# A change to a kernel

A Trainium2 kernel in raw Bass. Each change is traced through the code before it is run; then its result is given, and at the end why.

## The inputs

From the reference program:

~~~python
D_MODEL = 1024
BATCH = 1
SEQ = 512
DEPTH = 1
CHUNK = 64
N_LEFT_CHUNKS = 8
BAND = (N_LEFT_CHUNKS + 1) * CHUNK
A_HEADS = 8
A_HEAD_DIM = 64
A_WIDTH = A_HEADS * A_HEAD_DIM
REL_CLIP = 256
B_HEADS = 8
B_HEAD_DIM = 64
B_WIDTH = B_HEADS * B_HEAD_DIM
IDX_HEADS = 8
IDX_DIM = 32
TOPK_MAX = 256
Q_BLOCK = 128
ROPE_THETA = 500000.0
ROT_DIM_B = B_HEAD_DIM // 4
ROT_DIM_IDX = IDX_DIM // 4
EPS = 1e-6
NEG = -1e30
SPLIT_SIZES = (
    A_WIDTH, A_WIDTH, A_WIDTH, A_WIDTH,
    B_WIDTH, B_HEAD_DIM, B_HEAD_DIM, B_WIDTH,
    IDX_HEADS * IDX_DIM, IDX_DIM, IDX_HEADS,
    D_MODEL, D_MODEL,
)
IN_WIDTH = sum(SPLIT_SIZES)
DEPTH_2 = 2
N_MIXERS = 2
N_A_LAYERS = (DEPTH_2 + 1) // 2
N_B_LAYERS = DEPTH_2 // 2
HG_HEADS = 6
HG_KDIM = 128
HG_VDIM = 128
HG_CHUNK = 64
HG_F = HG_HEADS * HG_KDIM
HG_V = HG_HEADS * HG_VDIM
MLA_HEADS = 6
MLA_Q_LORA = 384
MLA_KV_LORA = 256
MLA_NOPE = 128
MLA_ROPE = 64
MLA_QK = MLA_NOPE + MLA_ROPE
MLA_VDIM = 128
ROPE_THETA_2 = 10000.0
MIX_W = 768
def setup_inputs(seed=0):
    out = dict(first_inputs(seed))
    for name, value in second_inputs(seed + 1).items():
        if name != "x":
            out[name + "_2"] = value
    return out
def setup_inputs(seed=0):
    import zlib
    import numpy as np
    out = dict(_drawn_inputs(seed))
    spreads = {}
    factors = {'norm_gain': 3.452,
     'b_merge': 8.0,
     'rel_bias': 5.569,
     'mix_norm_g_2': 3.402,
     'ffn_norm_g_2': 2.84,
     'mem_norm_g_2': 8.0,
     'mem_q_norm_g_2': 8.0,
     'mem_k_norm_g_2': 8.0,
     'conv_b_2': 2.913,
     'hg_lb_logits_2': 2.902,
     'hg_out_norm_g_2': 4.622,
     'mla_qa_norm_g_2': 8.0,
     'mla_kva_norm_g_2': 8.0,
     'mla_q_norm_g_2': 8.0,
     'mla_k_norm_g_2': 8.0}
    for name, (base, spread) in spreads.items():
        noise = np.random.default_rng([zlib.crc32(name.encode()), seed]).standard_normal(out[name].shape)
        drawn = base * np.exp(spread * noise) if base else spread * noise
        out[name] = __import__('jax').numpy.asarray(drawn.astype(out[name].dtype))
    for name, factor in factors.items():
        out[name] = (out[name] * factor).astype(out[name].dtype)
    return out
~~~

## The kernel

This version passes the check below. Parts that the changes do not touch are left out, as marked.

~~~python
from contextlib import ExitStack
import numpy as np
import concourse.bass as bass
from concourse import mybir
F32 = mybir.dt.float32
F32R = mybir.dt.float32r
I32 = mybir.dt.int32
I8 = mybir.dt.int8
ALU = mybir.AluOpType
ACT = mybir.ActivationFunctionType
P = 128
TOK = 512
NT = TOK // P
D = 1024
KD = D // P
CHUNK = 64
EPS = 1e-6
NEG = -1e30
TAKEN = -3e38
BARRED = -1e38
TOPK = 128
DH = 64
NHEAD = 8
IDXH = 8
IDXD = 32
MEM = 256
HG = 6
LEVELS = [64, 32, 16, 8, 4, 2, 1]
MLH = 6
FF = 22
RING = 4
SPLIT = 2
SLAB = 1024
COLS = {}
def _col(name, n):
    COLS[name] = (sum(c for _, c in COLS.values()), n)
# ... lines 37 to 41 left out
NCOL = sum(c for _, c in COLS.values())
class Job:
    def __init__(self, slabs, banks, kts, empties):
        self.slabs, self.banks, self.kts, self.empties = slabs, banks, kts, empties
        self.done = slabs[-1] + 1
# ... lines 47 to 49 left out
    def add(name, nslab, nbank, kts, who):
        nonlocal n, u
        jobs[name] = Job(list(range(n, n + nslab)), list(range(u, u + nbank)), kts, who)
        n += nslab
        u += nbank
        for _ in range(nbank):
            count[who] += 1
            emptied.append((who, count[who]))
# ... lines 58 to 90 left out
    def ffn(l):
        for k in range(KD):
            add(f"wo{l}{k}", 1, 1, KD, "dve")
        for k in range(FF):
            add(f"ua{l}_{k}", 1, 1, KD, "dve")
            add(f"ub{l}_{k}", 1, 1, KD, "dve")
        for k in range(KD):
            add(f"dn{l}{k}", 3, 1, FF, "dve")
# ... lines 99 to 114 left out
    ffn(1)
    return jobs, emptied, n
JOBS, EMPTIED, NSLAB = plan_stream()
XLB = {0: 0, 1: KD, 3: 3 * KD, 4: 4 * KD, 5: 5 * KD, 6: 6 * KD}
def plan_heads():
    plan, idx = {}, 0
    for names, parts in (([f"mk{l}{k}" for l in range(2) for k in range(2)], 1),
                         ([f"ho{h}" for h in range(HG)], 1), (["qm00", "qm01"], 1), (["cq"], 3), (["ckv"], 2),
                         (["qm10", "qm11"], 1), ([f"qn{h}" for h in range(MLH)], 2),
                         ([f"kn{h}" for h in range(MLH)], 2)):
        for name in names:
            plan[name] = (len(plan), list(range(idx, idx + parts)))
            idx += parts
    return plan
HEADS = plan_heads()
XTB = XLB
_t1 = 6.28125
_t2 = float(np.round((2 * np.pi - _t1) * 2 ** 20) / 2 ** 20)
TURN = (_t1, _t2, float(2 * np.pi - _t1 - _t2))
HALFTURN = 3.1415925
ROUND = 12582912.0
def build(nc, stream, xt_in, memt_in, pars, convp, consts, rope_tabs, toep, masks8, resets, cz_in, pos_in, out):
    with ExitStack() as ctx:
        BASE = 16512
        KB = 1024
        def at(name, shape, kb, dt=F32):
            return nc.alloc_sbuf_tensor_at(name, shape, dt, offset=BASE + int(kb * KB))
        def bank(name):
            return ctx.enter_context(nc.psum_tensor(name, [P, TOK], F32))
        def sem(name):
            return ctx.enter_context(nc.semaphore(name))
        X = at("X", [P, KD, TOK], 0)
        XH = at("XH", [P, KD, TOK], 16, F32R)
        XL = at("XL", [P, KD, TOK], 32, F32R)
        RAW = at("RAW", [P, RING, SLAB], 48)
        WH = at("WH", [P, SPLIT, SLAB], 64, F32R)
        WL = at("WL", [P, SPLIT, SLAB], 72, F32R)
        CONST = at("CONST", [P, 7, P], 80)
        IDENT, ONES, BONES, ROTB, ROTI, ROTM, CHB = (CONST[:, i, :] for i in range(7))
        CZ = at("CZ", [P, TOK], 84)
        PAR = at("PAR", [P, NCOL], 86)
        LBC = at("LBC", [P, 6 * HG], 87)
        CW = at("CW", [P, 2, FF, 8], 88)
        SB = at("SB", [P, 2, TOK], 90)
        PB = at("PB", [P, 3, TOK], 94)
        PT = at("PT", [P, 2, TOK], 100)
        SQ = at("SQ", [P, 2, TOK], 104)
        RS = at("RS", [P, TOK], 108)
        TMP = at("TMP", [P, 2, TOK], 110)
        ST = at("ST", [P, 32], 114)
        MX8 = at("MX8", [P, 8], 114.75)
        A0 = 115
        QA = at("QA", [P, 4, TOK], A0 + 0)
        KA = at("KA", [P, 4, TOK], A0 + 8)
        VA = at("VA", [P, NT, 512], A0 + 16)
        QB = at("QB", [P, 4, TOK], A0 + 24)
        GA = at("GA", [P, 4, TOK], A0 + 32)
        GB = at("GB", [P, 4, TOK], A0 + 40)
        TP = at("TP", [P, 2, 2, TOK], A0 + 48)
        IQ = at("IQ", [P, 2, TOK], A0 + 48)
        IK = at("IK", [P, TOK], A0 + 52)
        COSI = at("COSI", [P, TOK], A0 + 54)
        SINI = at("SINI", [P, TOK], A0 + 56)
        KBT = at("KBT", [P, TOK], A0 + 58)
        COSB = at("COSB", [P, TOK], A0 + 60)
        SINB = at("SINB", [P, TOK], A0 + 62)
        VB = at("VB", [P, NT, DH], A0 + 64)
        IW = at("IW", [P, NT, IDXH], A0 + 65)
        MB = at("MB", [P, 1152], A0 + 66)
        ZA = at("ZA", [P, KD, TOK], A0 + 71)
        YAH = at("YAH", [P, 4, TOK], A0 + 0, F32R)
        YAL = at("YAL", [P, 4, TOK], A0 + 8, F32R)
        YBL = at("YBL", [P, 4, TOK], A0 + 16, F32R)
        YBH = at("YBH", [P, 4, TOK], A0 + 24, F32R)
        MH = at("MH", [P, KD, TOK], A0 + 32, F32R)
        ML = at("ML", [P, KD, TOK], A0 + 48, F32R)
        MRAW = at("MRAW", [P, KD, MEM], A0 + 0)
        MKT = [at(f"MKT{l}", [P, 2, MEM], A0 + 84 + 4 * l) for l in range(2)]
        MVT = [at(f"MVT{l}", [P, 2, MEM], A0 + 86 + 4 * l) for l in range(2)]
        YH = at("YH", [P, KD, TOK], A0 + 0, F32R)
        YL = at("YL", [P, KD, TOK], A0 + 16, F32R)
        HK = at("HK", [P, HG, TOK], A0 + 0)
        HB = at("HB", [P, HG, TOK], A0 + 16)
        HQ = at("HQ", [P, HG, TOK], A0 + 32)
        HV = at("HV", [P, NT, HG * P], A0 + 44)
        HGT = at("HGT", [P, HG, TOK], A0 + 56)
        QM = at("QM", [P, 2, TOK], A0 + 68)
        MSK = at("MSK", [P, 8, P], A0 + 72, I8)
        MSKI = at("MSKI", [P, 8, P], A0 + 76, I32)
        AX = at("AX", [P, 6, P], A0 + 73)
        QX = at("QX", [P, TOK], A0 + 76)
        KX = at("KX", [P, TOK], A0 + 78)
        KX2 = at("KX2", [P, 3, P], A0 + 80)
        RESET = at("RESET", [P, TOK], A0 + 82)
        GH = at("GH", [P, FF, TOK], A0 + 0, F32R)
        GL = at("GL", [P, FF, TOK], A0 + 44, F32R)
        YH1 = at("YH1", [P, KD, TOK], A0 + 0, F32R)
        YL1 = at("YL1", [P, KD, TOK], A0 + 16, F32R)
        QN = at("QN", [P, MLH, TOK], A0 + 0)
        KN = at("KN", [P, MLH, TOK], A0 + 16)
        QR = at("QR", [P, 3, TOK], A0 + 32)
        KR = at("KR", [P, 3, TOK], A0 + 38)
        MV = at("MV", [P, NT, MLH * P], A0 + 44)
        CQH = at("CQH", [P, 3, TOK], A0 + 44, F32R)
        CQL = at("CQL", [P, 3, TOK], A0 + 50, F32R)
        QM1 = at("QM1", [P, 2, TOK], A0 + 56)
        CQ = at("CQ", [P, 3, TOK], A0 + 60)
        CKV = at("CKV", [P, 2, TOK], A0 + 66)
        KPE = at("KPE", [P, TOK], A0 + 70)
        CKH = at("CKH", [P, 2, TOK], A0 + 72, F32R)
        CKL = at("CKL", [P, 2, TOK], A0 + 76, F32R)
        COSM = at("COSM", [P, TOK], A0 + 80)
        SINM = at("SINM", [P, TOK], A0 + 82)
        POSI = at("POSI", [P, TOK], A0 + 84, I32)
        KPR = at("KPR", [P, TOK], A0 + 60)
        HALF = [slice(0, DH), slice(DH, P)]
        RH = [RS[:, :], SB[:, 1, :]]
        DB = [bank(f"DB{i}") for i in range(4)]
        SC = [bank(f"SC{i}") for i in range(2)]
        TB = bank("TB")
        OB = bank("OB")
        RB = [TB, OB]
        def col(name, i=0):
            c = COLS[name][0] + i
            return PAR[:, c:c + 1]
        raw_in = [sem(f"raw_in{i}") for i in range(RING)]
        turn_begun = sem("turn_begun")
        hi_done = sem("hi_done")
        lo_done = sem("lo_done")
        slab_used = sem("slab_used")
        act_emptied = sem("act_emptied")
        dve_emptied = sem("dve_emptied")
# ... lines 247 to 304 left out
        def steps_a():
            for p in range(4):
                for i in range(NT):
                    for e in range(2):
                        r = slice(DH * e, DH * e + DH)
                        w = P * (i + 1)
                        h = 2 * p + e
                        yield dict(qk=[(QA[r, p, P * i:P * i + P], KA[r, p, 0:w])], w=w,
                                   bias=TP[:, p % 2, e, TOK - w:TOK],
                                   v=[VA[:, s, DH * h:DH * h + DH] for s in range(i + 1)],
                                   o=OB[r, P * i:P * i + P], first=(i == 0 and e == 0), last=(i == NT - 1 and e == 1),
                                   kind="a", grp=p)
        def steps_b():
            for p in range(4):
                for i in range(NT):
                    for e in range(2):
                        r = slice(DH * e, DH * e + DH)
                        w = P * (i + 1)
                        off = {1: 0, 2: 256, 3: 640}.get(i, 0)
                        yield dict(qk=[(QB[r, p, P * i:P * i + P], KBT[r, 0:w])], w=w,
                                   bias=CHB if i == 0 else MB[:, off:off + w],
                                   v=[VB[:, s, :] for s in range(i + 1)],
                                   o=OB[r, P * i:P * i + P], first=(i == 0 and e == 0), last=(i == NT - 1 and e == 1),
                                   kind="b", grp=p)
        def steps_m(l):
            q = QM if l == 0 else QM1
            for p in range(2):
                for i in range(NT):
                    for e in range(2):
                        r = slice(DH * e, DH * e + DH)
                        h = 2 * p + e
                        yield dict(qk=[(q[r, p, P * i:P * i + P], MKT[l][r, p, :])], w=MEM,
                                   bias=CZ[:, 0:MEM],
                                   v=[MVT[l][:, s, DH * h:DH * h + DH] for s in range(2)],
                                   o=OB[r, P * i:P * i + P], first=(i == 0 and e == 0), last=(i == NT - 1 and e == 1),
                                   kind=f"m{l}", grp=p)
        def steps_l():
            for h in range(MLH):
                r = slice(DH * (h % 2), DH * (h % 2) + DH)
                for i in range(NT):
                    w = P * (i + 1)
                    yield dict(qk=[(QN[:, h, P * i:P * i + P], KN[:, h, 0:w]),
                                   (QR[r, h // 2, P * i:P * i + P], KR[r, h // 2, 0:w])], w=w,
                               bias=CZ[:, TOK - w:TOK],
                               v=[MV[:, s, P * h:P * h + P] for s in range(i + 1)],
                               o=OB[:, P * i:P * i + P], first=(i == 0), last=(i == NT - 1),
                               kind="l", grp=h)
        segments, g, grp = {}, 0, 0
        for name, it in (("ab", list(steps_a()) + list(steps_b())), ("m0", list(steps_m(0))),
                         ("l", list(steps_l())), ("m1", list(steps_m(1)))):
# ... lines 355 to 361 left out
        def _(sp):
            for j in range(RING):
                sp.dma_start(RAW[:, j, :], stream[j]).then_inc(raw_in[j], 16)
            with sp.Fori(1, NSLAB // RING) as it:
                for j in range(RING):
                    sp.wait_ge(lo_done, it * RING + (j - RING + 1))
                    sp.dma_start(RAW[:, j, :], stream[bass.ds(it * RING + j, 1)].rearrange("o p n -> (o p) n")
                                 ).then_inc(raw_in[j], 16)
            for n in range(NSLAB // RING * RING, NSLAB):
                sp.wait_ge(lo_done, n - RING + 1)
                sp.dma_start(RAW[:, n % RING, :], stream[n]).then_inc(raw_in[n % RING], 16)
            for m in range(KD):
                sp.wait_ge(dve_emptied, EMPTIED[JOBS[f"dn1{m}"].banks[0]][1])
                sp.dma_start(out[m], X[:, m, :]).then_inc(out_done, 16)
            sp.wait_ge(out_done, 16 * KD)
        @block.gpsimd
        def _(pool):
            def split(j, n, loop, used):
                s = j % SPLIT
                pool.wait_ge(raw_in[j], 16)
                if used is not None:
                    pool.wait_ge(slab_used, used)
                pool.wait_ge(raw_in[j], loop)
                if j == 0:
                    pool.sem_inc(turn_begun, 1)
                    pool.wait_ge(raw_in[j], 16)
                nc.gpsimd.tensor_copy(WH[:, s, :], RAW[:, j, :]).then_inc(hi_done, 1)
                pool.wait_ge(hi_done, n + 1)
                nc.gpsimd.tensor_tensor(WL[:, s, :], RAW[:, j, :], WH[:, s, :].bitcast(F32),
                                        ALU.subtract).then_inc(lo_done, 1)
            for j in range(RING):
                split(j, j, 16, j - SPLIT + 1 if j >= SPLIT else None)
            with pool.Fori(1, NSLAB // RING) as it:
                for j in range(RING):
                    split(j, it * RING + j, it * 16 + 16, it * RING + (j - SPLIT + 1))
            for n in range(NSLAB // RING * RING, NSLAB):
                split(n % RING, n, n // RING * 16 + 16, n - SPLIT + 1)
        @block.tensor
        def _(pe):
            mm = nc.tensor.matmul
            def wait_empty(u):
                if u >= 4:
                    who, c = EMPTIED[u - 4]
                    pe.wait_ge(act_emptied if who == "act" else dve_emptied, c)
            def feature_job(name, hi, lo, n=TOK, xready=None):
                job = JOBS[name]
                u = job.banks[0]
                wait_empty(u)
                o = DB[u % 4][:, 0:n]
                for k in range(job.kts):
                    sl = job.slabs[k // 8]
                    s, c = sl % SPLIT, slice(P * (k % 8), P * (k % 8) + P)
                    if k % 8 == 0:
                        pe.wait_ge(lo_done, sl + 1)
                    if xready is not None:
                        pe.wait_ge(xl_done, xready + k + 1)
                    mm(o, WH[:, s, c], hi(k), start=(k == 0), stop=False)
                    mm(o, WH[:, s, c], lo(k), start=False, stop=False)
                    last = mm(o, WL[:, s, c], hi(k), start=False, stop=(k == job.kts - 1))
                    if k % 8 == 7 or k == job.kts - 1:
                        last.then_inc(slab_used, 1)
            def token_job(name, hi, lo, n, tiles=NT, xready=None):
                job = JOBS[name]
# ... lines 425 to 427 left out
                for j, sl in enumerate(job.slabs):
                    pe.wait_ge(lo_done, sl + 1)
                    s = sl % SPLIT
                    for kk in range(per):
# ... lines 432 to 434 left out
                        for t in range(tiles):
# ... lines 436 to 439 left out
                            last = mm(o, hi(k)[:, ts], WL[:, s, c], start=False, stop=(k == job.kts - 1))
                    last.then_inc(slab_used, 1)
            def xh(k):
                return XH[:, k, :]
            def xl(k):
                return XL[:, k, :]
            def norm_sum(q, n=TOK):
                for k in range(KD):
                    pe.wait_ge(sq_done, KD * q + k + 1)
                    mm(SC[0][:, 0:n], ONES, SQ[:, k % 2, 0:n], start=(k == 0), stop=(k == KD - 1)).then_inc(ss_done, 1)
            def attention(seg):
                n = len(seg)
                for k in range(n + 3):
                    if k < n:
                        s = seg[k]
                        if s["g"] >= 2:
                            pe.wait_ge(bm_done, s["g"] - 1)
                        for a, (l, r) in enumerate(s["qk"]):
                            last = mm(SC[s["g"] % 2][:, 0:s["w"]], l, r, start=(a == 0), stop=(a == len(s["qk"]) - 1))
                        last.then_inc(qk_done, 1)
                    if 2 <= k < n + 2:
                        s = seg[k - 2]
                        pe.wait_ge(nrm_done, s["g"] + 1)
                        if s["g"]:
                            pe.wait_ge(pt_done, s["g"])
                        for t in range(s["w"] // P):
                            last = nc.tensor.transpose(TB[:, P * t:P * t + P], PB[:, s["g"] % 3, P * t:P * t + P], IDENT)
                        last.then_inc(tr_done, 1)
                    if 3 <= k < n + 3:
                        s = seg[k - 3]
                        pe.wait_ge(pt_done, s["g"] + 1)
                        if s["first"] and s["group"]:
                            pe.wait_ge(o_out, s["group"])
                        nv = s["w"] // P
                        for t in range(nv):
                            last = mm(s["o"], s["v"][t], PT[:, s["g"] % 2, P * t:P * t + P], start=(t == 0), stop=(t == nv - 1))
                        last.then_inc(pv_done, 1)
            def rotate(r, mat, src, ready):
                pe.wait_ge(*ready)
                if r >= 2:
                    pe.wait_ge(roped, r - 1)
                mm(RB[r % 2][:, :], mat, src, start=True, stop=True).then_inc(rot_done, 1)
            def emptied(name):
                return act_emptied, EMPTIED[JOBS[name].banks[-1]][1]
            def head_sum(name, mats, n, rows=(slice(0, P), slice(0, P), slice(0, P))):
                q, idxs = HEADS[name]
                if q >= 2:
                    pe.wait_ge(hs_std, q - 1)
                for a, idx in enumerate(idxs):
                    pe.wait_ge(hs_sq, idx + 1)
                    mm(SC[q % 2][:, 0:n], mats[a][rows[a], :], SQ[rows[a], idx % 2, 0:n], start=(a == 0),
                       stop=(a == len(idxs) - 1)).then_inc(hs_ss, 1)
# ... lines 492 to 603 left out
            def tail(l, hi, lo, ni):
                for k in range(KD):
                    feature_job(f"wo{l}{k}", hi, lo)
                pe.drain().then_inc(arena_free, 1)
                norm_sum(ni)
                ja = JOBS[f"ua{l}_0"]
                s0, u0 = ja.slabs[0], ja.banks[0]
                d0 = EMPTIED[u0 - 4][1]
                with pe.Fori(0, FF // 2) as it:
                    for j in range(4):
                        pe.wait_ge(dve_emptied, it * 4 + (d0 + j))
                        pe.wait_ge(lo_done, it * 4 + (s0 + j + 1))
                        s = (s0 + j) % SPLIT
                        for k in range(KD):
                            c = slice(P * k, P * k + P)
                            o = DB[(u0 + j) % 4][:, :]
                            if j == 0:
                                pe.wait_ge(xl_done, XLB[ni] + k + 1)
                            mm(o, WH[:, s, c], xh(k), start=(k == 0), stop=False)
                            mm(o, WH[:, s, c], xl(k), start=False, stop=False)
                            last = mm(o, WL[:, s, c], xh(k), start=False, stop=(k == KD - 1))
                        last.then_inc(slab_used, 1)
                pe.wait_ge(g_done, FF * (l + 1))
                jd = JOBS[f"dn{l}0"]
                s0, u0 = jd.slabs[0], jd.banks[0]
                d0 = EMPTIED[u0 - 4][1]
                with pe.Fori(0, KD // 4) as it:
                    for j in range(4):
                        pe.wait_ge(dve_emptied, it * 4 + (d0 + j))
                        o = DB[(u0 + j) % 4][:, :]
                        for k in range(FF):
                            sl = s0 + 3 * j + k // 8
                            s, c = sl % SPLIT, slice(P * (k % 8), P * (k % 8) + P)
                            if k % 8 == 0:
                                pe.wait_ge(lo_done, it * 12 + (sl + 1))
                            mm(o, WH[:, s, c], GH[:, k, :], start=(k == 0), stop=False)
                            mm(o, WH[:, s, c], GL[:, k, :], start=False, stop=False)
                            last = mm(o, WL[:, s, c], GH[:, k, :], start=False, stop=(k == FF - 1))
                            if k % 8 == 7 or k == FF - 1:
                                last.then_inc(slab_used, 1)
                pe.drain().then_inc(arena_free, 1)
            tail(0, lambda j: YH[:, j, :], lambda j: YL[:, j, :], 4)
# ... lines 646 to 677 left out
            pe.wait_ge(o_out, 18)
            tail(1, lambda j: YH1[:, j, :], lambda j: YL1[:, j, :], 6)
        @block.scalar
        def _(act):
            A = nc.scalar.activation
            def job_ready(name):
                act.wait_ge(slab_used, JOBS[name].done)
            def evac(name, dst, func=ACT.Copy, t=0, width=TOK, **kw):
                job_ready(name)
                A(dst, DB[JOBS[name].banks[t] % 4][:, 0:width], func, **kw).then_inc(act_emptied, 1)
            def norm(ni, src, ready, n=TOK, halves=((0, 0),)):
                for k in range(KD):
                    ready(k)
                    if k >= 2:
                        act.wait_ge(ss_done, KD * ni + k - 1)
                    A(SQ[:, k % 2, 0:n], src(k), ACT.Square).then_inc(sq_done, 1)
                act.wait_ge(ss_done, KD * ni + KD)
                if ni >= 3:
                    act.wait_ge(hs_done, {3: HEADS["mk11"], 4: HEADS["qm01"], 5: HEADS["qm01"], 6: HEADS["kn5"]}[ni][0] + 1)
                A(RS[:, 0:n], SC[0][:, 0:n], ACT.Sqrt, scale=1.0 / D, bias=col("eps")).then_inc(std_done, 1)
                for l, base in halves:
                    for k in range(KD):
                        act.wait_ge(xt_done, base + k + 1)
                        A(XH[:, k, n * l:n * l + n], TMP[:, k % 2, 0:n], ACT.Copy).then_inc(xh_done, 1)
            def head_square(idx, src, n=TOK, rows=slice(0, P)):
                if idx >= 2:
                    act.wait_ge(hs_ss, idx - 1)
                A(SQ[rows, idx % 2, 0:n], src, ACT.Square).then_inc(hs_sq, 1)
            def head_std(name, scale, eps, n=TOK):
                q, idxs = HEADS[name]
                act.wait_ge(hs_ss, idxs[-1] + 1)
                if q >= 2:
                    act.wait_ge(hs_done, q - 1)
                A(RH[q % 2][:, 0:n], SC[q % 2][:, 0:n], ACT.Sqrt, scale=scale, bias=col("eps", eps)).then_inc(hs_std, 1)
            def attention(seg, after=None):
                n = len(seg)
                for k in range(n + 2):
                    if k < n:
                        s = seg[k]
                        g = s["g"]
                        act.wait_ge(bm_done, g + 1)
                        if g >= 3:
                            act.wait_ge(tr_done, g - 2)
                        A(PB[:, g % 3, 0:s["w"]], SB[:, g % 2, 0:s["w"]], ACT.Exp, scale=-1.0,
                          bias=ST[:, g % 4:g % 4 + 1], accum_out=ST[:, 8 + g % 4:9 + g % 4]).then_inc(exp_done, 1)
                        if after is not None:
                            after(s)
                    if k >= 2:
                        s = seg[k - 2]
                        g = s["g"]
                        act.wait_ge(tr_done, g + 1)
                        if g >= 2:
                            act.wait_ge(pv_done, g - 1)
                        A(PT[:, g % 2, 0:s["w"]], TB[:, 0:s["w"]], ACT.Copy).then_inc(pt_done, 1)
            act.dma_start(PAR[:, :], pars).then_inc(consts_in, 16)
            act.dma_start(CONST[:, :, :], consts).then_inc(consts_in, 16)
# ... lines 734 to 736 left out
            act.dma_start(CW[:, :, :, :], convp).then_inc(consts_in, 16)
            for i, t in enumerate((COSI, SINI, COSB, SINB)):
                act.dma_start(t[:, :], rope_tabs[i]).then_inc(tabs_in, 16)
            act.wait_ge(lb_e, 1)
            A(LBC[:, 0:18], LBC[:, 0:18], ACT.Exp).then_inc(lb_e, 1)
            act.wait_ge(x_in, 16 * KD)
            act.wait_ge(consts_in, 16 * 4)
            norm(0, lambda k: X[:, k, :], lambda k: None)
            job_ready("vbiw")
            for t in range(NT):
                b = DB[JOBS["vbiw"].banks[t] % 4]
                A(VB[:, t, :], b[:, 0:DH], ACT.Copy)
                A(IW[:, t, :], b[:, DH:DH + IDXH], ACT.Copy, scale=float(IDXH ** -0.5 * IDXD ** -0.5)).then_inc(act_emptied, 1)
            evac("iq0", IQ[:, 0, :])
            evac("iq1", IQ[:, 1, :])
# ... lines 752 to 781 left out
            def next_bias(s):
                if s["kind"] == "a" and s["last"] and s["grp"] < 2:
                    act.dma_start(TP[:, s["grp"], :, :], toep[s["grp"] + 2]).then_inc(toep_in[s["grp"]], 16)
            attention(segments["ab"], next_bias)
            for k in range(KD):
                if k >= 2:
                    act.wait_ge(zb_used, k - 1)
                evac(f"zb{k}", SQ[:, k % 2, :], ACT.Sigmoid, bias=col("bm1", k))
            act.wait_ge(arena_free, 1)
            act.dma_start(MRAW[:, :, :], memt_in).then_inc(mem_in, 16)
            act.wait_ge(zb_used, KD)
            act.dma_start(MSKI[:, :, :], masks8).then_inc(hg_in, 16)
            act.dma_start(RESET[:, :], resets).then_inc(hg_in, 16)
            act.wait_ge(mem_in, 16)
            norm(1, lambda k: MRAW[:, k, :], lambda k: None, MEM, ((0, XTB[1]), (1, XTB[1] + KD)))
            norm(2, lambda k: X[:, k, :], lambda k: act.wait_ge(dve_emptied, EMPTIED[JOBS[f"o1_{k}"].banks[0]][1]),
                 halves=())
            for l in range(2):
                for k in range(2):
                    evac(f"mk{l}{k}", MKT[l][:, k, :], width=MEM)
# ... lines 802 to 804 left out
            for l in range(2):
                for k in range(2):
                    act.wait_ge(act_emptied, EMPTIED[JOBS[f"mk{l}{k}"].banks[0]][1])
                    head_square(HEADS[f"mk{l}{k}"][1][0], MKT[l][:, k, :], MEM)
                    head_std(f"mk{l}{k}", 1.0 / DH, 0, MEM)
            norm(3, lambda k: X[:, k, :], lambda k: act.wait_ge(x_new, k + 1), halves=((0, XTB[3]),))
            for k in range(HG):
                job_ready(f"hf{k}")
# ... lines 813 to 818 left out
            for k in range(HG):
                act.wait_ge(act_emptied, EMPTIED[JOBS[f"hf{k}"].banks[0]][1])
                A(HB[:, k, :], HB[:, k, :], ACT.Ln, scale=LBC[:, 30 + k:31 + k], bias=LBC[:, 24 + k:25 + k]).then_inc(hf_ln, 1)
            for k in range(2):
# ... lines 823 to 825 left out
            def head_out(h):
                act.wait_ge(ho_mm, h + 1)
                A(HQ[:, h, :], OB[:, :], ACT.Copy).then_inc(ho_out, 1)
            for h in range(HG):
                for l in range(7):
# ... lines 831 to 842 left out
            head_out(HG - 1)
            act.wait_ge(act_emptied, EMPTIED[JOBS["qm01"].banks[0]][1])
            for k in range(HG):
                A(HGT[:, k, :], HGT[:, k, :], ACT.Silu).then_inc(hg_silu, 1)
# ... lines 847 to 854 left out
            attention(segments["m0"])
            def tail(l, ni):
                norm(ni, lambda k: X[:, k, :],
                     lambda k: act.wait_ge(dve_emptied, EMPTIED[JOBS[f"wo{l}{k}"].banks[0]][1]), halves=((0, XTB[ni]),))
                ja = JOBS[f"ua{l}_0"]
                s0, u0, base = ja.slabs[0], ja.banks[0], FF * l
                with act.Fori(0, FF // 2) as it:
                    for jj in range(2):
                        act.wait_ge(cv_g, it * 2 + (base + 2 * l + jj + 1))
                        for e, dst in ((0, SB), (1, PB)):
                            j = 2 * jj + e
                            w = CW[:, l, bass.ds(it * 2 + jj, 1), :].rearrange("p o c -> p (o c)")
                            act.wait_ge(slab_used, it * 4 + (s0 + j + 1))
                            A(dst[:, jj, :], DB[(u0 + j) % 4][:, :], ACT.Identity, scale=w[:, 4 * e + 2:4 * e + 3],
                              bias=w[:, 4 * e + 3:4 * e + 4]).then_inc(cv_i, 1)
                        act.wait_ge(dve_emptied, it * 4 + (EMPTIED[u0 + 2 * jj][1]))
                        A(PT[:, jj, :], SB[:, jj, :], ACT.Silu).then_inc(cv_s, 1)
            tail(0, 4)
            act.wait_ge(arena_free, 4)
            act.dma_start(POSI[:, :], pos_in.partition_broadcast(P)).then_inc(pos_ready, 16)
            norm(5, lambda k: X[:, k, :], lambda k: act.wait_ge(dve_emptied, EMPTIED[JOBS[f"dn0{k}"].banks[0]][1]),
                 halves=((0, XTB[5]),))
            for k in range(3):
                evac(f"cq{k}", CQ[:, k, :])
            for k in range(3):
                act.wait_ge(act_emptied, EMPTIED[JOBS[f"cq{k}"].banks[0]][1])
                head_square(HEADS["cq"][1][k], CQ[:, k, :]) if k < 2 else None
            for k in range(2):
                evac(f"ckv{k}", CKV[:, k, :])
            head_square(HEADS["cq"][1][2], CQ[:, 2, :])
            head_std("cq", 1.0 / 384, 0)
            act.wait_ge(act_emptied, EMPTIED[JOBS["ckv1"].banks[0]][1])
            evac("kpe", KPE[:, :])
            for k in range(2):
                head_square(HEADS["ckv"][1][k], CKV[:, k, :])
            head_std("ckv", 1.0 / 256, 0)
            for k in range(2):
                evac(f"qm1{k}", QM1[:, k, :])
            act.wait_ge(act_emptied, EMPTIED[JOBS["qm11"].banks[0]][1])
            for k in range(2):
                head_square(HEADS[f"qm1{k}"][1][0], QM1[:, k, :])
# ... lines 896 to 904 left out
            for k in range(MLH):
                evac(f"ukn{k}", KN[:, k, :])
                q, idxs = HEADS[f"qn{k}"]
                act.wait_ge(act_emptied, EMPTIED[JOBS["uqr2"].banks[0]][1])
                head_square(idxs[0], QN[:, k, :])
                head_square(idxs[1], QR[HALF[k % 2], k // 2, :], rows=HALF[k % 2])
# ... lines 911 to 914 left out
            for k in range(MLH):
                q, idxs = HEADS[f"kn{k}"]
                act.wait_ge(act_emptied, EMPTIED[JOBS["ukn5"].banks[0]][1])
                head_square(idxs[0], KN[:, k, :])
                head_square(idxs[1], KPE[HALF[0], :], rows=HALF[0])
# ... lines 920 to 924 left out
        def _(dve):
            V = nc.vector
            chain = [0]
            def link(ins):
                chain[0] += 1
                ins.then_inc(dve_chain, 1)
                dve.wait_ge(dve_chain, chain[0])
            def norm(ni, srcs):
                dve.wait_ge(std_done, ni + 1)
                n = srcs[0][0].shape[-1]
                link(V.reciprocal(RS[:, 0:n], RS[:, 0:n]))
                base = XTB[ni]
                for a in range(len(srcs) + 1):
                    if a < len(srcs):
                        src, gain, _ = srcs[a]
                        if base + a >= 2:
                            dve.wait_ge(xl_done, base + a - 1)
                        V.scalar_tensor_tensor(TMP[:, a % 2, 0:n], src, gain, RS[:, 0:n], ALU.mult, ALU.mult).then_inc(xt_done, 1)
                    if a:
                        src, _, (k, c) = srcs[a - 1]
                        dve.wait_ge(xh_done, base + a)
                        V.tensor_tensor(XL[:, k, c], TMP[:, (a - 1) % 2, 0:n], XH[:, k, c].bitcast(F32),
                                        ALU.subtract).then_inc(xl_done, 1)
            def x_norm(ni, gain):
                norm(ni, [(X[:, k, :], col(gain, k), (k, slice(0, TOK))) for k in range(KD)])
            def split_out(hi, lo, src, signal=None):
                link(V.tensor_copy(hi, src))
                last = V.tensor_tensor(lo, src, hi.bitcast(F32), ALU.subtract)
                if signal is None:
                    link(last)
                else:
                    last.then_inc(signal, 1)
            def rope(r, x, cos, sin):
                dve.wait_ge(rot_done, r + 1)
                if r:
                    dve.wait_ge(roped, r)
                link(V.tensor_tensor(TMP[:, 0, :], RB[r % 2][:, :], sin, ALU.mult))
                link(V.tensor_tensor(x, x, cos, ALU.mult))
                V.tensor_tensor(x, x, TMP[:, 0, :], ALU.add).then_inc(roped, 1)
            def add_to_x(name, k):
                j = JOBS[name]
                dve.wait_ge(slab_used, j.done)
                V.tensor_tensor(X[:, k, :], X[:, k, :], DB[j.banks[0] % 4][:, :], ALU.add).then_inc(dve_emptied, 1)
            def head_root(name, n=TOK):
                q = HEADS[name][0]
                dve.wait_ge(hs_std, q + 1)
                link(V.reciprocal(RH[q % 2][:, 0:n], RH[q % 2][:, 0:n]))
                return RH[q % 2][:, 0:n]
            def group_out(s):
                dve.wait_ge(pv_done, s["g"] + 1)
                p = s["grp"]
                if s["kind"] in "ab":
                    gate, hi, lo = (GA, YAH, YAL) if s["kind"] == "a" else (GB, YBH, YBL)
                    link(V.tensor_tensor(TMP[:, 0, :], OB[:, :], gate[:, p, :], ALU.mult))
                    split_out(hi[:, p, :], lo[:, p, :], TMP[:, 0, :], o_out)
                else:
                    hi, lo, t = {"m0": (YH, YL, 6 + p), "m1": (YH1, YL1, 6 + p), "l": (YH1, YL1, p)}[s["kind"]]
                    split_out(hi[:, t, :], lo[:, t, :], OB[:, :], o_out)
            def attention(seg):
                n = len(seg)
                for k in range(n + 4):
                    if k < n:
                        s = seg[k]
                        g = s["g"]
                        if s["kind"] == "a" and s["first"]:
                            dve.wait_ge(toep_in[s["grp"] % 2], 16 * (1 + s["grp"] // 2))
                        dve.wait_ge(qk_done, g + 1)
                        if g >= 2:
                            dve.wait_ge(exp_done, g - 1)
                        V.tensor_tensor_reduce(out=SB[:, g % 2, 0:s["w"]], in0=SC[g % 2][:, 0:s["w"]], in1=s["bias"],
                                               scale=-1.0, scalar=3.0e38, op0=ALU.add, op1=ALU.min,
                                               accum_out=ST[:, g % 4:g % 4 + 1]).then_inc(bm_done, 1)
                    if 1 <= k <= n:
                        s = seg[k - 1]
                        g = s["g"]
                        dve.wait_ge(exp_done, g + 1)
                        link(V.reciprocal(ST[:, 16 + g % 4:17 + g % 4], ST[:, 8 + g % 4:9 + g % 4]))
                        V.tensor_scalar(PB[:, g % 3, 0:s["w"]], PB[:, g % 3, 0:s["w"]], ST[:, 16 + g % 4:17 + g % 4],
                                        None, ALU.mult).then_inc(nrm_done, 1)
                    if k >= 4 and seg[k - 4]["last"]:
                        group_out(seg[k - 4])
# ... lines 1006 to 1056 left out
            for k in range(KD):
                ja, jb = JOBS[f"pa{k}"], JOBS[f"pb{k}"]
                dve.wait_ge(slab_used, ja.done)
                V.tensor_tensor(TMP[:, 0, :], DB[ja.banks[0] % 4][:, :], ZA[:, k, :], ALU.mult).then_inc(dve_emptied, 1)
                dve.wait_ge(slab_used, jb.done)
                dve.wait_ge(act_emptied, EMPTIED[JOBS[f"zb{k}"].banks[0]][1])
                V.tensor_tensor(TMP[:, 1, :], DB[jb.banks[0] % 4][:, :], SQ[:, k % 2, :], ALU.mult).then_inc(dve_emptied, 1)
                dve.wait_ge(dve_emptied, EMPTIED[jb.banks[0]][1])
                link(V.tensor_tensor(TMP[:, 0, :], TMP[:, 0, :], TMP[:, 1, :], ALU.add))
                split_out(MH[:, k, :], ML[:, k, :], TMP[:, 0, :], zb_used)
# ... lines 1067 to 1091 left out
            link(V.tensor_copy(MSK[:, :, :], MSKI[:, :, :]))
            dve.wait_ge(act_emptied, EMPTIED[JOBS["hq5"].banks[0]][1])
            for h in range(HG):
                b, q_, k_ = HB[:, h, :], HQ[:, h, :], HK[:, h, :]
# ... lines 1096 to 1120 left out
                        def v(a):
                            return a.rearrange("p (n s m) -> p n s m", s=2, m=m)
# ... lines 1123 to 1172 left out
            attention(segments["m0"])
            def tail(l, ni, gain):
                for k in range(KD):
                    add_to_x(f"wo{l}{k}", k)
                dve.wait_ge(arena_free, {0: 3, 1: 6}[l])
                x_norm(ni, gain)
                ja = JOBS[f"ua{l}_0"]
                u0, base, c0 = ja.banks[0], FF * l, chain[0]
                d0 = EMPTIED[u0][1]
                V.drain().then_inc(cv_g, 2)
                with dve.Fori(0, FF // 2) as it:
                    for jj in range(2):
                        pair = it * 2 + (base + jj)
                        for e, dst in ((0, SB), (1, PB)):
                            j = 2 * jj + e
                            y, u = dst[:, jj, :], DB[(u0 + j) % 4]
                            w = CW[:, l, bass.ds(it * 2 + jj, 1), :].rearrange("p o c -> p (o c)")
                            dve.wait_ge(cv_i, it * 4 + (2 * base + j + 1))
                            V.scalar_tensor_tensor(y[:, 1:TOK], u[:, 0:TOK - 1], w[:, 4 * e + 1:4 * e + 2], y[:, 1:TOK],
                                                   ALU.mult, ALU.add).then_inc(dve_chain, 1)
                            dve.wait_ge(dve_chain, it * 6 + (c0 + 3 * jj + e + 1))
                            V.scalar_tensor_tensor(y[:, 2:TOK], u[:, 0:TOK - 2], w[:, 4 * e:4 * e + 1], y[:, 2:TOK],
                                                   ALU.mult, ALU.add).then_inc(dve_emptied, 1)
                        dve.wait_ge(dve_emptied, it * 4 + (d0 + 2 * jj + 1))
                        dve.wait_ge(cv_s, pair + 1)
                        V.tensor_tensor(TMP[:, jj, :], PT[:, jj, :], PB[:, jj, :], ALU.mult).then_inc(cv_g, 1)
                        dve.wait_ge(cv_g, pair + (2 * l + 3))
                        gh = GH[:, bass.ds(it * 2 + jj, 1), :].rearrange("p o n -> p (o n)")
                        gl = GL[:, bass.ds(it * 2 + jj, 1), :].rearrange("p o n -> p (o n)")
                        V.tensor_copy(gh, TMP[:, jj, :]).then_inc(dve_chain, 1)
                        dve.wait_ge(dve_chain, it * 6 + (c0 + 3 * jj + 3))
                        V.tensor_tensor(gl, TMP[:, jj, :], gh.bitcast(F32), ALU.subtract).then_inc(g_done, 1)
                chain[0] = c0 + 6 * (FF // 2)
                jd = JOBS[f"dn{l}0"]
                s0, u0 = jd.slabs[0], jd.banks[0]
                with dve.Fori(0, KD // 4) as it:
                    for j in range(4):
                        dve.wait_ge(slab_used, it * 12 + (s0 + 3 * j + 3))
                        x = X[:, bass.ds(it * 4 + j, 1), :].rearrange("p o n -> p (o n)")
                        V.tensor_tensor(x, x, DB[(u0 + j) % 4][:, :], ALU.add).then_inc(dve_emptied, 1)
            tail(0, 4, "ffn0")
            x_norm(5, "mix1")
# ... lines 1215 to 1236 left out
            dve.wait_ge(hs_done, HEADS["ckv"][0] + 1)
            dve.wait_ge(act_emptied, EMPTIED[JOBS["kpe"].banks[0]][1])
            V.tensor_scalar(KPR[:, :], KPE[:, :], col("kn", 1), None, ALU.mult).then_inc(gain_done, 1)
            for k in range(2):
# ... lines 1241 to 1260 left out
def host_layout(inputs):
# ... lines 1262 to 1266 left out
    stream = np.zeros((NSLAB, P, SLAB), np.float32)
    def tiles(w):
        return w.reshape(-1, P, w.shape[1]).transpose(1, 0, 2)
    def feature(name, w):
        t = tiles(w)
        for a, n in enumerate(JOBS[name].slabs):
            part = t[:, 8 * a:8 * a + 8, :]
            stream[n, :, :part.shape[1] * P] = part.reshape(P, -1)
    def token(name, w):
        t, slabs = tiles(w), JOBS[name].slabs
        per = t.shape[1] // len(slabs)
        for a, n in enumerate(slabs):
            part = t[:, per * a:per * a + per, :]
            stream[n, :, :per * w.shape[1]] = part.reshape(P, -1)
    def c(w, k):
        return w[:, P * k:P * k + P]
# ... lines 1283 to 1329 left out
    def cols(v):
        return v.reshape(-1, P).T
# ... lines 1332 to 1334 left out
    for name, v in (("norm_gain", cols(f["norm_gain"][0])), ("final_gain", cols(f["final_norm_gain"])),
# ... lines 1336 to 1339 left out
                    ("mq0", cols(np.tile(f["mem_q_norm_g_2"][0], 2))), ("mq1", cols(np.tile(f["mem_q_norm_g_2"][1], 2))),
                    ("mk0", cols(np.tile(f["mem_k_norm_g_2"][0], 2))), ("mk1", cols(np.tile(f["mem_k_norm_g_2"][1], 2))),
# ... lines 1342 to 1345 left out
                    ("inv", cols(np.tile(inv_m, 4))),
                    ("eps", np.tile(np.array([EPS, DH * EPS, 192 * EPS], np.float32), (P, 1)))):
# ... lines 1348 to 1354 left out
    def rotation(head, rot):
        m, half = np.zeros((P, P), np.float32), rot // 2
        for b in range(0, P, head):
            for j in range(half):
                m[b + half + j, b + j] = -1.0
                m[b + j, b + half + j] = 1.0
        return m
# ... lines 1362 to 1366 left out
    def rope_table(head, rot):
        half = rot // 2
        inv = (np.float32(500000.0) ** (-np.arange(half, dtype=np.float32) / np.float32(half))).astype(np.float32)
        ang = (np.arange(TOK, dtype=np.float32)[None, :] * inv[:, None]).astype(np.float64)
        c_, s_ = np.ones((P, TOK), np.float32), np.zeros((P, TOK), np.float32)
        for b in range(0, P, head):
            for a in range(2):
                c_[b + half * a:b + half * a + half] = np.cos(ang)
                s_[b + half * a:b + half * a + half] = np.sin(ang)
        return c_, s_
# ... lines 1377 to 1384 left out
    resets = np.tile((np.arange(TOK) % P != 0).astype(np.float32), (P, 1))
# ... lines 1386 to 1388 left out
    return dict(stream=stream, xt=xt, memt=memt, pars=pars, convp=convp, consts=consts, rope=rope_tabs,
                toep=toep, masks8=masks8, resets=resets, cz=cz, pos=f["positions_2"][0].astype(np.int32))
def kernel(**inputs):
# ... lines 1392 to 1395 left out
    for name, a in host_layout(inputs).items():
        a = np.ascontiguousarray(a)
        arrays[f"in_{name}_dram"] = a
        args.append(nc.dram_tensor(f"in_{name}_dram", a.shape, mybir.dt.from_np(a.dtype), kind="ExternalInput").ap())
    out = nc.dram_tensor("out_dram", (KD, P, TOK), F32, kind="ExternalOutput").ap()
# ... lines 1401 to 1405 left out
~~~

## The check

Each version is built for the chip and then run in the instruction-level simulator with its race detector on. The run must end, and the outputs must be finite and agree with the reference within bounds. A version can fail by a data race, a semaphore race, a deadlock, NaN or inf, wrong values, a read of memory that it has not written, or a refusal by the build. The simulator fills memory that was never written with NaN and refuses most reads of bytes that still belong to an earlier tile. The race detector takes semaphore waits and drains, with what follows from them, as order. Queue order serves between TensorE's matmuls and transposes, except in the row-tile case below; on another engine it does not order a compute instruction's write after an earlier compute instruction's read, whatever the distance. It also counts as data races, when nothing orders them, two engines on one PSUM bank and 32-partition quadrant, reads included; two matmuls from different row tiles of one tiling mode into one bank and quadrant; and two Pool instructions in which different Q7 cores both read or both write the same 16 partitions, the cores being counted from each operand's start partition. A wait on an engine's compute instruction covers its earlier compute instructions. Most reads of SBUF or PSUM bytes last written under another tensor's name are refused, padding included.

## Change 1, to the kernel above

~~~diff
--- before.py
+++ after.py
@@ -115,6 +115,7 @@
     ffn(1)
     return jobs, emptied, n
 JOBS, EMPTIED, NSLAB = plan_stream()
+NSLAB = -(-(NSLAB + SPLIT) // RING) * RING
 XLB = {0: 0, 1: KD, 3: 3 * KD, 4: 4 * KD, 5: 5 * KD, 6: 6 * KD}
 def plan_heads():
     plan, idx = {}, 0
@@ -238,7 +239,6 @@
             c = COLS[name][0] + i
             return PAR[:, c:c + 1]
         raw_in = [sem(f"raw_in{i}") for i in range(RING)]
-        turn_begun = sem("turn_begun")
         hi_done = sem("hi_done")
         lo_done = sem("lo_done")
         slab_used = sem("slab_used")
@@ -367,35 +367,20 @@
                     sp.wait_ge(lo_done, it * RING + (j - RING + 1))
                     sp.dma_start(RAW[:, j, :], stream[bass.ds(it * RING + j, 1)].rearrange("o p n -> (o p) n")
                                  ).then_inc(raw_in[j], 16)
-            for n in range(NSLAB // RING * RING, NSLAB):
-                sp.wait_ge(lo_done, n - RING + 1)
-                sp.dma_start(RAW[:, n % RING, :], stream[n]).then_inc(raw_in[n % RING], 16)
             for m in range(KD):
                 sp.wait_ge(dve_emptied, EMPTIED[JOBS[f"dn1{m}"].banks[0]][1])
                 sp.dma_start(out[m], X[:, m, :]).then_inc(out_done, 16)
             sp.wait_ge(out_done, 16 * KD)
         @block.gpsimd
         def _(pool):
-            def split(j, n, loop, used):
+            def low(j, n):
                 s = j % SPLIT
-                pool.wait_ge(raw_in[j], 16)
-                if used is not None:
-                    pool.wait_ge(slab_used, used)
-                pool.wait_ge(raw_in[j], loop)
-                if j == 0:
-                    pool.sem_inc(turn_begun, 1)
-                    pool.wait_ge(raw_in[j], 16)
-                nc.gpsimd.tensor_copy(WH[:, s, :], RAW[:, j, :]).then_inc(hi_done, 1)
                 pool.wait_ge(hi_done, n + 1)
                 nc.gpsimd.tensor_tensor(WL[:, s, :], RAW[:, j, :], WH[:, s, :].bitcast(F32),
                                         ALU.subtract).then_inc(lo_done, 1)
-            for j in range(RING):
-                split(j, j, 16, j - SPLIT + 1 if j >= SPLIT else None)
-            with pool.Fori(1, NSLAB // RING) as it:
+            with pool.Fori(0, NSLAB // RING) as it:
                 for j in range(RING):
-                    split(j, it * RING + j, it * 16 + 16, it * RING + (j - SPLIT + 1))
-            for n in range(NSLAB // RING * RING, NSLAB):
-                split(n % RING, n, n // RING * 16 + 16, n - SPLIT + 1)
+                    low(j, it * RING + j)
         @block.tensor
         def _(pe):
             mm = nc.tensor.matmul
@@ -443,8 +428,8 @@
                 return XH[:, k, :]
             def xl(k):
                 return XL[:, k, :]
-            def norm_sum(q, n=TOK):
-                for k in range(KD):
+            def norm_sum(q, n=TOK, only=None):
+                for k in range(KD) if only is None else [only]:
                     pe.wait_ge(sq_done, KD * q + k + 1)
                     mm(SC[0][:, 0:n], ONES, SQ[:, k % 2, 0:n], start=(k == 0), stop=(k == KD - 1)).then_inc(ss_done, 1)
             def attention(seg):
@@ -604,8 +589,10 @@
             def tail(l, hi, lo, ni):
                 for k in range(KD):
                     feature_job(f"wo{l}{k}", hi, lo)
+                    if k:
+                        norm_sum(ni, only=k - 1)
                 pe.drain().then_inc(arena_free, 1)
-                norm_sum(ni)
+                norm_sum(ni, only=KD - 1)
                 ja = JOBS[f"ua{l}_0"]
                 s0, u0 = ja.slabs[0], ja.banks[0]
                 d0 = EMPTIED[u0 - 4][1]
@@ -680,7 +667,18 @@
         @block.scalar
         def _(act):
             A = nc.scalar.activation
+            split_next = [0]
+            def high(n, turn=0, turns=0):
+                if n >= SPLIT:
+                    act.wait_ge(slab_used, turn * turns + (n - SPLIT + 1))
+                act.wait_ge(raw_in[n % RING], turn * (16 * turns // RING) + 16 * (n // RING + 1))
+                A(WH[:, n % SPLIT, :], RAW[:, n % RING, :], ACT.Copy).then_inc(hi_done, 1)
+            def split_past(name):
+                while split_next[0] < JOBS[name].done + SPLIT:
+                    high(split_next[0])
+                    split_next[0] += 1
             def job_ready(name):
+                split_past(name)
                 act.wait_ge(slab_used, JOBS[name].done)
             def evac(name, dst, func=ACT.Copy, t=0, width=TOK, **kw):
                 job_ready(name)
@@ -697,6 +695,8 @@
                 A(RS[:, 0:n], SC[0][:, 0:n], ACT.Sqrt, scale=1.0 / D, bias=col("eps")).then_inc(std_done, 1)
                 for l, base in halves:
                     for k in range(KD):
+                        if ni == 1 and k % 4 == 3:
+                            split_past(f"o1_{2 + 2 * l + k // 4}")
                         act.wait_ge(xt_done, base + k + 1)
                         A(XH[:, k, n * l:n * l + n], TMP[:, k % 2, 0:n], ACT.Copy).then_inc(xh_done, 1)
             def head_square(idx, src, n=TOK, rows=slice(0, P)):
@@ -737,6 +737,9 @@
             act.dma_start(CW[:, :, :, :], convp).then_inc(consts_in, 16)
             for i, t in enumerate((COSI, SINI, COSB, SINB)):
                 act.dma_start(t[:, :], rope_tabs[i]).then_inc(tabs_in, 16)
+            for n in range(SPLIT):
+                high(n)
+            split_next[0] = SPLIT
             act.wait_ge(lb_e, 1)
             A(LBC[:, 0:18], LBC[:, 0:18], ACT.Exp).then_inc(lb_e, 1)
             act.wait_ge(x_in, 16 * KD)
@@ -787,15 +790,20 @@
                 if k >= 2:
                     act.wait_ge(zb_used, k - 1)
                 evac(f"zb{k}", SQ[:, k % 2, :], ACT.Sigmoid, bias=col("bm1", k))
+                split_past(f"pb{k}")
             act.wait_ge(arena_free, 1)
             act.dma_start(MRAW[:, :, :], memt_in).then_inc(mem_in, 16)
             act.wait_ge(zb_used, KD)
             act.dma_start(MSKI[:, :, :], masks8).then_inc(hg_in, 16)
             act.dma_start(RESET[:, :], resets).then_inc(hg_in, 16)
             act.wait_ge(mem_in, 16)
+            split_past("o1_0")
+            split_past("o1_1")
             norm(1, lambda k: MRAW[:, k, :], lambda k: None, MEM, ((0, XTB[1]), (1, XTB[1] + KD)))
-            norm(2, lambda k: X[:, k, :], lambda k: act.wait_ge(dve_emptied, EMPTIED[JOBS[f"o1_{k}"].banks[0]][1]),
-                 halves=())
+            def added(name):
+                split_past(name)
+                act.wait_ge(dve_emptied, EMPTIED[JOBS[name].banks[0]][1])
+            norm(2, lambda k: X[:, k, :], lambda k: added(f"o1_{k}"), halves=())
             for l in range(2):
                 for k in range(2):
                     evac(f"mk{l}{k}", MKT[l][:, k, :], width=MEM)
@@ -855,7 +863,7 @@
             attention(segments["m0"])
             def tail(l, ni):
                 norm(ni, lambda k: X[:, k, :],
-                     lambda k: act.wait_ge(dve_emptied, EMPTIED[JOBS[f"wo{l}{k}"].banks[0]][1]), halves=((0, XTB[ni]),))
+                     lambda k: added(f"wo{l}{k}"), halves=((0, XTB[ni]),))
                 ja = JOBS[f"ua{l}_0"]
                 s0, u0, base = ja.slabs[0], ja.banks[0], FF * l
                 with act.Fori(0, FF // 2) as it:
@@ -864,11 +872,17 @@
                         for e, dst in ((0, SB), (1, PB)):
                             j = 2 * jj + e
                             w = CW[:, l, bass.ds(it * 2 + jj, 1), :].rearrange("p o c -> p (o c)")
+                            high(s0 + j + SPLIT, it, 4)
                             act.wait_ge(slab_used, it * 4 + (s0 + j + 1))
                             A(dst[:, jj, :], DB[(u0 + j) % 4][:, :], ACT.Identity, scale=w[:, 4 * e + 2:4 * e + 3],
                               bias=w[:, 4 * e + 3:4 * e + 4]).then_inc(cv_i, 1)
                         act.wait_ge(dve_emptied, it * 4 + (EMPTIED[u0 + 2 * jj][1]))
                         A(PT[:, jj, :], SB[:, jj, :], ACT.Silu).then_inc(cv_s, 1)
+                s0 = JOBS[f"dn{l}0"].slabs[0]
+                with act.Fori(0, KD // 4) as it:
+                    for j in range(12):
+                        high(s0 + j + SPLIT, it, 12)
+                split_next[0] = s0 + 3 * KD + SPLIT
             tail(0, 4)
             act.wait_ge(arena_free, 4)
             act.dma_start(POSI[:, :], pos_in.partition_broadcast(P)).then_inc(pos_ready, 16)
~~~

### Trace

1. Hunks in order.
 - `NSLAB` is padded to a multiple of `RING` after `SPLIT` is added.
 - `turn_begun` goes.
 - SP loses its remainder loop.
 - Pool loses the `tensor_copy` into `WH` and its `raw_in` and `slab_used` waits. It keeps the subtract into `WL`, over all `NSLAB // RING` turns.
 - `norm_sum` gains `only`, and the PE `tail` interleaves it with the `wo` jobs (bank SC[0]).
 - ACT gains `high`, `split_past` and `split_next`; `job_ready` calls `split_past`.
 - `split_past` calls are added in `norm` for ni=1, after `zb`, and before norm 1. `added` serves norm 2 and the tail.
 - The two tail loops on ACT gain `high(..., it, 4)` and `high(..., it, 12)`.

2. Operands of the new ACT copy. It reads `RAW` in F32 and writes `WH` in F32R, both in SBUF, with `ACT.Copy`. `XH` is also F32R and is filled by the same kind of ACT copy. The residual is taken from the written `WH`, so hi plus lo still rebuilds the weight. The operands are legal.

3. Is `WH`/`WL` reuse ordered now that Pool waits only on `hi_done`? Take slab 6 (slot 0).
 - ACT waits `slab_used` >= 6-2+1 = 5, so slabs 0 to 4 have been used by PE. PE used slab 4 after `lo_done` >= 5, so Pool's read of `WH` slot 0 for slab 4 is finished too. ACT may write.
 - Pool waits `hi_done` >= 7, and ACT's increment 7 follows that `slab_used` wait, so `WL` slot 0 is free as well.
 - PE reads after `lo_done` >= 7, which covers ACT's write through Pool's wait.
 - The chain closes on the printed waits.

4. Is `RAW` safe? For slab 6 (slot 2) ACT waits `raw_in[2]` >= 16*(1+1) = 32. Pool reads the slot behind `hi_done`. SP refills slot 2 with slab 10 only at `lo_done` >= 7, which follows both reads. A slot has one DMA in flight, and the next increment is issued only after the previous wait has passed. The Trainium skill's DMA page warns about two in-flight DMAs sharing one semaphore; here each slot has its own and the waits are for full multiples of 16. No semaphore race here.

5. The loop formulas of `high`. With `turns=4`, the `raw_in` step is 16*4//4 = 16 and the `slab_used` step is 4. With `turns=12` they are 48 and 12. Slots `n % RING` and `n % SPLIT` are fixed because 4 and 12 are multiples of both. In trip 0 with j=0, `high(s0+2)` waits `slab_used` >= s0+1, the same value as the next line's wait. In trip 10 with j=3, slab s0+45 is split. The `dn` loop starts at s0+44+2 = s0+46: no gap, no repeat. It ends at s0_dn+25, and `split_next` becomes s0_dn+26. This agrees.

6. Does `job_ready` now wait for more than before? `split_past(name)` ends with `high(done+1)`, which waits `slab_used` >= `done`. That is the value `job_ready` itself waits for. A hang can still arise where ACT waits on something that needs a slab not yet split.

7. The tail. At `ready(k)`, ACT splits until `wo_k` is used, then waits for DVE's add, then writes SQ for k>=2 after `ss_done` >= 8*ni+k-1. PE runs wo_0, wo_1, sum 0, wo_2, sum 1, and so on.
 - For k=2: ACT needs wo_2 used, and PE reaches it after sum 0, which needs sq 0, already issued. Then sq 2 needs sum 0, already done.
 - For k=7: wo_7 follows sum 5; sq 7 needs sum 5; then sum 7 comes after the drain.
 - No cycle. With the old whole `norm_sum` after wo_7, sq 2 would have blocked the slabs; the interleave removes that.
 - SC[0] is a different bank from DB, so its `start` clears nothing of the `wo` groups. Its first write waits on `sq_done`, which follows DVE's `wo_0` add and so DVE's attention reads of SC.

8. The FFN loops. Before `ua`, `split_next` stands at s0+2, so slabs s0 and s0+1 are ready. PE's first `ua` trip waits `xl_done`; ACT provides `xh_done` in `norm` before the loop. In `dn`, PE waits `g_done`, for which ACT has issued every Identity and Silu by then; ACT then blocks only on PE and on `raw_in`. Closed.

9. The `zb` loop. `evac(zb_k)` waits `zb_used` >= k-1, which needs pa and pb of k-2; `split_past(pb{k-2})` has already run. pb_k's use by PE needs only DVE-emptied or earlier ACT-emptied banks under either plausible order, though the order itself is in left-out `plan_stream`.

10. Norms 1 and 2. `split_past("o1_1")` needs PE to use o1_1 before norm 1's squares, and leaves o1_2 and o1_3 split. PE must then reach `norm_sum(1)` before o1_4. Calls inside the XH loop reach o1_5, which splits o1_6 and o1_7 as well. That is just what norm 2 needs, since its sq 2 waits for a `norm_sum(2)` that may follow all eight o1 jobs. Use of o1_4 needs the bank of o1_0 emptied by DVE, so DVE's add of o1_0 must come before the end of its norm 1. PE's and DVE's placement there is left out and stays open; the names chosen fit an interleaved order.

11. Does Pool's last turn get its `hi_done`? ACT makes old NSLAB + 2 copies, as dn1 is last. Pool waits up to the padded count. These agree only if old NSLAB is 2 modulo 4; otherwise Pool waits for ever. Estimate:
 - 24 for the six 512-wide projections, 5 for vbiw, kb, iq, ik; 16 for za, zb; 16 for pa, pb; 8 for o1; 8 for mk, mv: 77.
 - hf, hq and the gate 18, hv 6 or 8, qm0 2, first FFN 8+44+24 = 76: 179 or 181.
 - cq, ckv, kpe, qm1 8; uqn, uqr, ukn 15; uv 2; second FFN 76: 280 or 282.
 - Two 384-column hv halves hold two k-tiles per slab: 4 slabs each, 8 in all, giving 282 and 284 = 282+2 exactly. A 512+256 cut gives 6 and a hang. `plan_stream` is partly left out, so the verdict cannot rest on either.

12. Padded slabs: `stream` is zeros of size NSLAB, so their loads are defined. For the last, `high` waits `slab_used` equal to every real slab, which PE reaches. No PE read of them follows.

13. Weighing. No data race or semaphore race appears in the new handoff; values are unchanged. The riskiest new access is ACT's write of `WH` over a slot that PE and Pool read, closed by `act.wait_ge(slab_used, turn * turns + (n - SPLIT + 1))`. The remaining danger is a hang, from the padded count or from the o1/norm 1 order, both in left-out lines; the printed pacing fits an order that runs. The forecast is a pass, with a deadlock as the alternative.

Verdict before the run: it passes the check (chance of passing: 70 in 100).

### Result

The version passed the check.

## Why change 1 passed

A near version deadlocked:

~~~text
DeadlockException: Deadlock detected!
simulate(): machine quiescent with 45 timeline(s) still parked — deadlock:
  core 0 I-11007: parked on SemWait { wait: SyncWait { sync_type: semaphore, id: 106, ant_name: Some("slab_used"), wait_mode: sem_ge_imm, wait_value: Some(111), wait_reg: None }, receive_overhead_ns: 7 }
  core 0 I-12048: parked on SemWait { wait: SyncWait { sync_type: semaphore, id: 105, ant_name: Some("lo_done"), wait_mode: sem_ge_reg, wait_value: None, wait_reg: Some("SP_tmp_165") }, receive_overhead_ns: 0 }
[cut]
~~~

From that version to this one:

~~~diff
--- before.py
+++ after.py
@@ -429,6 +429,6 @@
             def xl(k):
                 return XL[:, k, :]
-            def norm_sum(q, n=TOK):
-                for k in range(KD):
+            def norm_sum(q, n=TOK, only=None):
+                for k in range(KD) if only is None else [only]:
                     pe.wait_ge(sq_done, KD * q + k + 1)
                     mm(SC[0][:, 0:n], ONES, SQ[:, k % 2, 0:n], start=(k == 0), stop=(k == KD - 1)).then_inc(ss_done, 1)
@@ -590,6 +590,8 @@
                 for k in range(KD):
                     feature_job(f"wo{l}{k}", hi, lo)
+                    if k:
+                        norm_sum(ni, only=k - 1)
                 pe.drain().then_inc(arena_free, 1)
-                norm_sum(ni)
+                norm_sum(ni, only=KD - 1)
                 ja = JOBS[f"ua{l}_0"]
                 s0, u0 = ja.slabs[0], ja.banks[0]
~~~

ACT now makes every `WH` slab, so each ACT wait must be met using slabs already split. The place that decides here is the norm inside `tail`. `added(f"wo{l}{k}")` splits only two slabs past `wo_k`, and from k=2 `norm` waits `act.wait_ge(ss_done, KD * ni + k - 1)`. The line `norm_sum(ni, only=k - 1)` inside PE's `wo` loop gives that count between jobs: sum 0 comes before `wo_2`.

In the near version `norm_sum(ni)` stood after all eight `wo` jobs. At k=2 ACT has split up to `wo_4` and parks on `ss_done`. PE then lacks the slab for `wo_5` and never reaches its sums. The parked wait `slab_used` >= 111 is likely DVE's `add_to_x` for `wo_5` in the first tail: step 11's estimate with eight `hv` slabs, most of whose jobs are in left-out lines, puts `wo_0` at slab 105, so `wo_5` is slab 110 and done at 111. The other parked wait is SP's, on `lo_done`, starved by the same stop.

Before change 1 Pool made `WH` itself and never waited on `ss_done`, so a whole `norm_sum(ni)` after the loop was safe. The rule comes from the code: an in-order queue that feeds another must not wait on work needing what it has not yet fed.

On a chip. No chip run of this version is shown, and a pass in the simulator leaves that open.

The trace in hindsight. The forecast was right. Step 7 decided it and foresaw the near version's hang: "sq 2 would have blocked the slabs".

One slip, step 1: "The two tail loops on ACT gain" `high`. ACT had one loop in `tail`; the `KD // 4` loop is new. Nothing rests on it.

Steps 9 to 11 rested on left-out lines. The pass settles them: Pool's padded count is met, and the o1/norm 1 order runs. Step 11's eight `hv` slabs recount to 77+18+8+2 = 105 before the first `wo_0` and 282 in all, padded to 284. The near message's 111 fits that; six slabs would put `wo_5` done at 109. No race was reported, which agrees with steps 3 and 4.

To carry over. When an engine that also takes part in a handshake becomes the producer of a shared weight stream, check at each of its waits that the other engine can reach the matching increment with only the slabs already produced.
